# A change to a kernel

A Trainium2 kernel in Tile for eight cores. Each change is traced through the code before it is run; then its result is given, and at the end why.

## The inputs

From the reference program:

~~~python
D_MODEL = 1024
BATCH = 1
SEQ = 128
DEPTH = 2
DEC_BATCH = 1
DEC_SEQ = 512
PAST_LEN = 128
GRID_W = 64
HEAD_DIM = 64
N_HEADS = 8
N_KV_HEADS = 2
GROUP = N_HEADS // N_KV_HEADS
ATTN_W = N_HEADS * HEAD_DIM
KV_W = N_KV_HEADS * HEAD_DIM
WINDOW = 128
BLOCK = 128
HY_W = 512
FILT_EMB = 33
FILT_BANDS = (FILT_EMB - 1) // 2
FILT_HIDDEN = 64
D_FF = 2816
CONV_W = 3
ROPE_BASE = 10000.0
LN_EPS = 1e-5
DEEPNORM_ALPHA = (2 * DEPTH) ** 0.25
DEEPNORM_BETA = (8 * DEPTH) ** -0.25
IN_COLS = ATTN_W + 2 * KV_W + 3 * HY_W + 2 * D_MODEL
SPLITS = [ATTN_W, ATTN_W + KV_W, ATTN_W + 2 * KV_W, ATTN_W + 2 * KV_W + 3 * HY_W,
          ATTN_W + 2 * KV_W + 3 * HY_W + D_MODEL]
kernel_name = 'hybrid_dit_swa_hyena_deepnorm_step'
~~~

The reference program's inputs, by name, type and shape, before any split over the cores:

~~~text
x_prompt: bfloat16 [1, 128, 1024]
x_sample: bfloat16 [1, 512, 1024]
cache_k: bfloat16 [1, 2, 128, 2, 64]
cache_v: bfloat16 [1, 2, 128, 2, 64]
c: bfloat16 [1, 1024]
c_ctx: bfloat16 [1024]
w_ada: bfloat16 [2, 1024, 6144]
b_ada: bfloat16 [2, 6144]
w_in: bfloat16 [2, 1024, 4352]
attn_sink: bfloat16 [2, 8]
hy_conv_w: bfloat16 [2, 3, 1536]
hy_conv_b: bfloat16 [2, 1536]
filt_w1: bfloat16 [2, 33, 64]
filt_b1: bfloat16 [2, 64]
filt_freq1: bfloat16 [2, 64]
filt_w2: bfloat16 [2, 64, 64]
filt_b2: bfloat16 [2, 64]
filt_freq2: bfloat16 [2, 64]
filt_w3: bfloat16 [2, 64, 1024]
hy_bias: bfloat16 [2, 512]
w_pa: bfloat16 [2, 512, 1024]
w_pb: bfloat16 [2, 512, 1024]
w_out: bfloat16 [2, 1024, 1024]
ln1_g: bfloat16 [2, 1024]
ln1_b: bfloat16 [2, 1024]
w_up: bfloat16 [2, 1024, 5632]
ffn_conv_w: bfloat16 [2, 3, 2816]
ffn_conv_b: bfloat16 [2, 2816]
w_down: bfloat16 [2, 2816, 1024]
ln2_g: bfloat16 [2, 1024]
ln2_b: bfloat16 [2, 1024]
~~~

## The kernel

This version passes the check below. Parts that the changes do not touch are left out, as marked.

~~~python
import math
import numpy as np
import concourse.bass as bass
from concourse import mybir
BF = mybir.dt.bfloat16
F32 = mybir.dt.float32
I32 = mybir.dt.int32
AF = mybir.ActivationFunctionType
OP = mybir.AluOpType
AX = mybir.AxisListType
import ml_dtypes
BF_NP = ml_dtypes.bfloat16
# ... lines 13 to 37 left out
def _tables():
# ... lines 39 to 70 left out
    C, S = dft(512)
# ... lines 72 to 101 left out
def segs(c0, c1):
    out = []
    if c0 < 128:
        out.append((c0, min(c1, 128), 1))
    if c1 > 128:
        out.append((max(c0, 128), c1, 0))
# ... lines 108 to 110 left out
def lntiles(c0, c1):
    t = list(range(c0, c1 - 127, 128))
    if t[-1] + 128 < c1:
        t.append(c1 - 128)
    return t
def kernel(tc, ins, outs):
# ... lines 117 to 120 left out
    mm_ = nc.tensor.matmul
    V = nc.vector
    S = nc.scalar
# ... lines 124 to 126 left out
    with es:
        P1 = es.enter_context(tc.sbuf_pool(name="p1", bufs=1))
        P2 = es.enter_context(tc.sbuf_pool(name="p2", bufs=2))
        PW = es.enter_context(tc.sbuf_pool(name="pw", bufs=1))
        PA = es.enter_context(tc.sbuf_pool(name="pa", bufs=2))
        PS = es.enter_context(tc.psum_pool(name="ps", bufs=1))
        def psum(tag, dt=F32, w=512):
            return PS.tile([128, w], dt, name="ps_" + tag, tag="ps", bufs=8)
# ... lines 135 to 140 left out
        def loads_after(inst):
            gate_on[0] = inst
# ... lines 143 to 151 left out
        def load_ada(l, s):
            t = PA.tile([128, 8, 128], BF, name="ada", tag="ada")
            dma(t[:], ins["w_ada"][l].rearrange("(k p) n -> p k n", p=128)[:, :, bass.ds(pid * 128 + s * 1024, 128)])
            ada_t[l, s] = t
        load_ada(0, 1)
        load_ada(0, 0)
# ... lines 158 to 199 left out
        for l in range(2):
# ... lines 201 to 203 left out
            fw.append((w1b, w2b, w3))
        def load_filt(l):
            w1b, w2b, w3 = fw[l]
            dma(w1b[:], ins["filt_w1"][l])
            for h in (0, 64):
                dma(w2b[h:h + 64], ins["filt_w2"][l])
                dma(w3[h:h + 64], ins["filt_w3"][l].rearrange("k (d c) -> k d c", d=2)[:, :, bass.ds(pid * 64, 64)])
# ... lines 211 to 229 left out
        tp = psum("sm", BF, 1024)
# ... lines 231 to 235 left out
        V.tensor_tensor(out=cT[:, 2:4, :], in0=cF[:], in1=cT[:, 0:2, :], op=OP.subtract)
        vt = P1.tile([128, 72], F32, name="vt")
        vta = P1.tile([128, 12], F32, name="vta")
        tp = psum("sm", BF, 1024)
# ... lines 240 to 242 left out
        def vec_filt():
            tp = psum("sm", BF, 1024)
            nc.tensor.transpose(tp[:, 0:8], vbf[:], ident[0:8, 0:8])
            V.tensor_copy(vtf[:], tp[:, 0:8])
        def vec_a():
            tp = psum("sm", BF, 1024)
# ... lines 249 to 252 left out
        def vec_b():
            tp = psum("sm", BF, 1024)
# ... lines 255 to 260 left out
        def ada_chunk(l, s):
            ps = psum("sm")
            for k in range(8):
                mm_(ps[:, 0:4], ada_t[l, s][:, k, :], cT[:, :, k], start=k == 0, stop=k == 7)
            b = vta[:, 2 * s + l:2 * s + l + 1]
            add, mul = (1.0, None) if s in (1, 4) else (0.0, 0.5 if s == 2 else None)
            lo = P2.tile([128, 2], F32, name="alo", tag="alo")
            V.tensor_scalar(out=lo[:], in0=ps[:, 2:4], scalar1=b, scalar2=add, op0=OP.add, op1=OP.add)
            V.tensor_tensor(out=modv[l][:, s, :], in0=ps[:, 0:2], in1=lo[:], op=OP.add)
# ... lines 270 to 272 left out
        def affine(l, which_ln, lm, ssc, ssh):
# ... lines 274 to 276 left out
            V.scalar_tensor_tensor(out=t[:, 1, :], in0=modv[lm][:, ssc, :], scalar=vcol(b, l), in1=modv[lm][:, ssh, :],
                                   op0=OP.mult, op1=OP.add)
# ... lines 279 to 284 left out
            gather(eab[l, which_ln][:], o[:])
        crt = {}
        def corr(l, which_ln, W, nc_):
            h = nc_ // 2
            cp = P1.tile([4, nc_], BF, name=f"crp{l}{which_ln}", tag="crp")
            cs = P1.tile([4, nc_], BF, name=f"crs{l}{which_ln}", tag="crs")
            E = eab[l, which_ln]
            for q in range(2):
                ps = psum("at")
                for k in range(8):
                    mm_(ps[0:40, :h], E[:, k, :], W[:, k, q * h:(q + 1) * h], start=k == 0, stop=k == 7)
                S.copy(cp[:, q * h:(q + 1) * h], ps[0:4, :h])
                V.tensor_copy(cs[:, q * h:(q + 1) * h], ps[32:36, :h])
            crt[l, which_ln] = (cs, cp)
        def corr_mm(ps, p, key, o, c0, c1):
            sg = segs(c0, c1)
            for i, (s0, s1, w) in enumerate(sg):
                mm_(ps[0:p, s0 - c0:s1 - c0], crt[key][w][:, o:o + p], lnr["rw"][c0][:, s0 - c0:s1 - c0], start=False, stop=True, skip_group_check=True)
# ... lines 303 to 305 left out
        ax = P2.tile([128, 640], F32, name="ax", tag="ax")
        xp = psum("mm", BF, 1024)
# ... lines 308 to 311 left out
        h_sb = P2.tile([128, 640], BF, name="h", tag="h")
        for c0, c1, w in segs(0, 640):
            V.tensor_scalar(out=h_sb[:, c0:c1], in0=xp[:, c0:c1], scalar1=modv[0][:, 1, w:w + 1],
                            scalar2=modv[0][:, 0, w:w + 1], op0=OP.mult, op1=OP.add)
        hmod = S.mul(ax[:], xp[:, 0:640], ALPHA)
        load_filt(0)
# ... lines 318 to 320 left out
        e2 = P1.tile([128, 8, 640], BF, name="e2")
# ... lines 322 to 324 left out
        est = [[P1.tile([128, 8, 10], F32, name=f"est{a}{b}") for b in range(2)] for a in range(2)]
# ... lines 326 to 328 left out
        def gather(dst, src, pattern="R p f -> S p R f", mode="repeat"):
            cc, sems = cc_box
            s = sems.pop(0)
            inc = cc.remote_dma_broadcast_einops(dst, src, remote_sem=s, **{mode: pattern})
            cc.wait_inc(s, inc, acquire=[dst])
# ... lines 334 to 343 left out
        def filt_prep(l):
            w1b, w2b, w3 = fw[l]
            w1f = P1.tile([33, 64], F32, name=f"w1f{l}", tag="w1f")
            V.tensor_copy(w1f[:], w1b[:])
            w2f = P1.tile([128, 64], F32, name=f"w2f{l}", tag="w2f")
            V.tensor_copy(w2f[:], w2b[:])
            fq = P1.tile([128, 4], F32, name=f"fq{l}", tag="fq")
            for a in range(2):
                V.tensor_scalar(out=fq[:, 2 * a:2 * a + 1], in0=vtf[:, 2 + 4 * a + l:3 + 4 * a + l], scalar1=1.0 / (2 * math.pi),
                                scalar2=None, op0=OP.mult)
                V.tensor_tensor(out=fq[:, 2 * a + 1:2 * a + 2], in0=fq[:, 2 * a:2 * a + 1], in1=vtf[:, 4 * a + l:4 * a + l + 1],
                                op=OP.mult)
            fst[l] = (w1f, w2f, fq)
        def filt_mlp(l, a):
            w1f, w2f, fq = fst[l][0:3]
            M = 1.5 * 2.0 ** 23
            ps = psum("mm")
            for h in range(2):
                if a == 0:
                    mm_(ps[h * 64:(h + 1) * 64, 0:384], w1f[:], cst["feats"][:, h * 384:(h + 1) * 384], start=True, stop=True)
                else:
                    mm_(ps[h * 64:(h + 1) * 64, 0:384], w2f[h * 64:(h + 1) * 64, :], fst[l][3][h * 64:(h + 1) * 64, :], start=True, stop=True)
            u = P2.tile([128, 512], F32, name="fu", tag="t1", bufs=3)
            V.tensor_scalar(out=u[:, :384], in0=ps[:, :384], scalar1=fq[:, 2 * a:2 * a + 1],
                            scalar2=fq[:, 2 * a + 1:2 * a + 2], op0=OP.mult, op1=OP.add)
            rn = P2.tile([128, 512], F32, name="frn", tag="t2", bufs=1)
            V.tensor_scalar(out=rn[:, :384], in0=u[:, :384], scalar1=M, scalar2=None, op0=OP.add)
            V.scalar_tensor_tensor(out=u[:, :384], in0=rn[:, :384], scalar=-M, in1=u[:, :384], op0=OP.add, op1=OP.subtract)
            h = P1.tile([128, 384], F32 if a == 0 else BF, name=f"fh{a}", tag="u2" if a == 0 else "fh1")
            S.activation(h[:], u[:, :384], AF.Sin, scale=-2 * math.pi)
            fst[l] = fst[l] + (h,)
        def filt_w3(l):
            h2 = fst[l][4]
            hw = P1.tile([128, 5, 128], F32, name="fhw", tag="pt")
            psA = psum("mm")
            psB = psum("mm")
            w3v = fw[l][2][:].rearrange("k d c -> k (d c)")
            for q in range(5):
                h, c = divmod(q * 128, 384)
                o = psB[:, c:c + 128] if h else psA[:, c:c + 128]
                mm_(o, h2[h * 64:(h + 1) * 64, c:c + 128], w3v[h * 64:(h + 1) * 64], start=True, stop=True)
            wv = cst["win"]
            V.tensor_tensor(out=hw[:, 0:3, :], in0=psA[:, 0:384].rearrange("p (a b) -> p a b", a=3), in1=wv[:, 0:3, :], op=OP.mult)
            V.tensor_tensor(out=hw[:, 3:5, :], in0=psB[:, 0:256].rearrange("p (a b) -> p a b", a=2), in1=wv[:, 3:5, :], op=OP.mult)
            for i in (0, 1):
                V.tensor_tensor(out=hw[0:1, i, 0:64], in0=hw[0:1, i, 0:64], in1=hyb[:, l, :], op=OP.add)
            hsd = P1.tile([128, 2, 5, 64], BF, name="fhsd", tag="fhsd")
            V.tensor_tensor(out=hsd[:, 0], in0=hw[:, :, 0:64], in1=hw[:, :, 64:128], op=OP.add)
            V.tensor_tensor(out=hsd[:, 1], in0=hw[:, :, 64:128], in1=hw[:, :, 0:64], op=OP.subtract)
            fst[l] = hsd
        def filt_dft(l):
            hsd = fst[l]
            ps = psum("mm")
            D = cst["dft"]
            for cs in range(2):
                for j in range(4):
                    o = cs * 256 + j * 64
                    for i in range(4):
                        mm_(ps[:, o:o + 64], D[:, cs, i, j * 128:(j + 1) * 128], hsd[:, cs, 1 + i, :], start=i == 0, stop=i == 3)
# ... lines 403 to 406 left out
            ps = psum("mm")
            Dp = cst["dftp"]
            for cs in range(2):
                mm_(ps[:, cs * 64:cs * 64 + 64], Dp[:, cs, :], hsd[:, cs, 0, :], start=True, stop=True)
# ... lines 411 to 420 left out
        def ctx_fin(l, t):
            ck, cv = t
            ps = psum("sm", BF, 1024)
            nc.tensor.transpose(ps[0:64, 0:128], ck[:], ident[:])
            ckT = P1.tile([64, 128], BF, name=f"ckT{l}")
            V.tensor_copy(ckT[:], ps[0:64, 0:128])
            return ckT, cv
        def load_pab(l):
            t = PW.tile([128, 8, 128], BF, name="wpab", tag="wpab")
            dma(t[0:64], ins["w_pa"][l].rearrange("(k p) n -> p k n", p=64))
            dma(t[64:128], ins["w_pb"][l].rearrange("(k p) n -> p k n", p=64))
            t2 = PW.tile([128, 8, 128], BF, name="wout", tag="wout")
            dma(t2[:], ins["w_out"][l].rearrange("(k p) n -> p k n", p=128))
            return t, t2
        def load_up(l):
            t = PW.tile([128, 8, 704], BF, name="wup", tag="wup")
# ... lines 437 to 446 stand in the diff
            return sq
        def ln_stats(yf, parts, eslot):
            ps = psum("at")
            tl = [(t, sq, c0) for sq, c0, c1 in parts for t in lntiles(c0, c1)]
            m = len(tl)
            for i, (t, sq, c0) in enumerate(tl):
                mm_(ps[:, i:i + 1], yf[:, t:t + 128], onesdf[:], start=True, stop=True)
            for i, (t, sq, c0) in enumerate(tl):
                mm_(ps[:, m + i:m + i + 1], sq[:, t - c0:t - c0 + 128], onesd[:], start=True, stop=True)
            st = P2.tile([128, 10], F32, name="st", tag="st")
            S.copy(st[:, 0:2 * m], ps[:, 0:2 * m])
            gather(eslot[:, :, 0:2 * m], st[:, 0:2 * m])
# ... lines 459 to 465 stand in the diff
            sc = P2.tile([128, 5, 4], BF, name="lsc", tag="lsc")
            V.scalar_tensor_tensor(out=sqm, in0=mu, scalar=-1.0, in1=mu, op0=OP.mult, op1=OP.mult)
            V.tensor_copy(sc[:, 0:m, 0], mu)
            V.tensor_tensor(out=ve, in0=sqm, in1=sm[:, m:2 * m], op=OP.add)
            V.tensor_scalar(out=ve, in0=ve, scalar1=0.0, scalar2=EPS, op0=OP.max, op1=OP.add)
            wi = P2.tile([128, 5], I32, name="lwi", tag="lwi")
            V.tensor_scalar(out=wi[:, 0:m], in0=ve.bitcast(I32), scalar1=1, scalar2=None, op0=OP.logical_shift_right)
            V.tensor_scalar(out=y0.bitcast(I32), in0=wi[:, 0:m], scalar1=-1.0, scalar2=float(0x5F3759DF), op0=OP.mult, op1=OP.add)
            V.tensor_tensor(out=q, in0=y0, in1=y0, op=OP.mult)
            V.tensor_scalar(out=ys, in0=y0, scalar1=0.375, scalar2=None, op0=OP.mult)
            V.tensor_tensor(out=w1, in0=q, in1=ve, op=OP.mult)
            V.scalar_tensor_tensor(out=q, in0=w1, scalar=-10.0 / 3.0, in1=w1, op0=OP.add, op1=OP.mult)
            V.scalar_tensor_tensor(out=r, in0=q, scalar=5.0, in1=ys, op0=OP.add, op1=OP.mult)
            V.tensor_copy(sc[:, 0:m, 2], r)
            V.tensor_tensor(out=sc[:, 0:m, 1], in0=ve, in1=r, op=OP.mult)
            V.tensor_tensor(out=sc[:, 0:m, 3], in0=r, in1=sc[:, 0:m, 2], op=OP.subtract)
            return sc
        def ln_rows(sc, ranges):
# ... lines 484 to 486 left out
            pt = psum("at", BF, 1024)
            for i, t in enumerate(tl):
                nc.tensor.transpose(pt[0:4, i * 128:(i + 1) * 128], sc[:, i, :], ident[:])
            rw = P2.tile([4, 640], BF, name="rw", tag="rw")
# ... lines 491 to 496 left out
        def ln_rows2(t):
            rw, c0, ranges = t
            for r0, r1 in ranges:
                pr = psum("at")
                mm_(pr[:, :r1 - r0], cst["sel"][:, 0, :], rw[:, r0 - c0:r1 - c0], start=True, stop=True)
                S.copy(rbc[:, r0:r1], pr[:, :r1 - r0])
                lnr["rw"][r0] = rw[:, r0 - c0:r1 - c0]
        def ln_apply(yf, c0, c1, eng=None):
            n = c1 - c0
            pm = psum("at")
            mm_(pm[:, :n], cst["sel"][:, 1, :], lnr["rw"][c0], start=True, stop=True)
            t1 = P2.tile([128, 512], F32, name="t1", tag="t1", bufs=3)
# ... lines 509 to 517 left out
        layer_w = {}
        marks = {}
        ipp = {}
        def ip_mm(l, ci, j, B):
            c0, c1 = DCH[ci]
            n = c1 - c0
            src = e1[l]
            W = win_t[l]
            ps = psum("mm")
            for k in range(8):
                i = mm_(ps[:, :n], W[:, k, j * 128:(j + 1) * 128], src[:, k, c0:c1], start=k == 0, stop=k == 7)
                marks.setdefault(("in", l), i)
                if j == 3:
                    marks.setdefault(("gate", l), i)
            ipp[ci, j] = ps
        def ip_ev(l, ci, j, B):
            c0, c1 = DCH[ci]
            n = c1 - c0
            ps = ipp[ci, j]
# ... lines 537 to 545 left out
            if j == 0:
                ev(B["kq"][:, c0:c1], 0, 128, c0, c1, 0)
                for s0, s1, w in segs(c0, c1):
# ... lines 549 to 553 left out
                    if l:
                        cr = P2.tile([128, 260], F32, name="cr", tag="cr", bufs=1)
                        nc.gpsimd.tensor_tensor(out=cr[:, :ns], in0=cos, in1=rbc[:, s0:s1], op=OP.mult)
                        cos = cr[:, :ns]
                    pr = psum("at")
                    mm_(pr[:, :ns], cst["rot"][:], B["kq"][:, s0:s1], start=True, stop=True)
                    ta = P2.tile([128, 512], F32, name="ra", tag="t1", bufs=3)
                    V.tensor_tensor(out=ta[:, :ns], in0=ps[:, s0 - c0:s1 - c0], in1=cos, op=OP.mult)
                    tb = P2.tile([128, 512], F32, name="rb", tag="t2", bufs=1)
                    V.tensor_tensor(out=tb[:, :ns], in0=pr[:, :ns], in1=cst["sin"][:, s0 - 128:s1 - 128], op=OP.mult)
                    V.tensor_tensor(out=B["k"][:, s0:s1], in0=ta[0:64, :ns], in1=tb[0:64, :ns], op=OP.add)
                    nc.gpsimd.tensor_tensor(out=B["q"][:, s0:s1], in0=ta[64:128, :ns], in1=tb[64:128, :ns], op=OP.add)
# ... lines 566 to 572 left out
            else:
                src = ps[:, :n]
                if l:
                    t = P2.tile([128, 512], F32, name="gt", tag="t1", bufs=3)
# ... lines 577 to 580 left out
        def ip(l, ci, j, B):
            ip_mm(l, ci, j, B)
            ip_ev(l, ci, j, B)
        cwt = [None, None]
        def conv_diags(l):
            t = P1.tile([128, 6, 128], BF, name="cw", tag="cw")
            for r in range(3):
                nc.gpsimd.tensor_scalar(out=t[:, r, :], in0=ident[:], scalar1=vcol(r, l), scalar2=None, op0=OP.mult)
                nc.gpsimd.tensor_scalar(out=t[0:64, 3 + r, 0:64], in0=ident[0:64, 0:64], scalar1=vcol(4 + r, l, 0, 64), scalar2=None, op0=OP.mult)
            cwt[l] = t
        def conv(l, B, c0, c1):
            n = c1 - c0
            t = cwt[l]
            p1 = psum("mm")
            p2 = psum("mm")
            for s0, s1, w in segs(c0, c1):
                a = zc(s0)
                m = s1 - s0
                for r in range(3):
                    mm_(p1[:, s0 - c0:s1 - c0], t[:, r, :], zb1[:, a + r - 1:a + r - 1 + m], start=r == 0, stop=r == 2)
                for r in range(3):
                    mm_(p2[0:64, s0 - c0:s1 - c0], t[0:64, 3 + r, 0:64], zb2[:, a + r - 1:a + r - 1 + m], start=r == 0, stop=r == 2)
            S.activation(B["xx"][:, c0:c1], p1[:, :n], AF.Identity, bias=vcol(3, l))
            V.scalar_tensor_tensor(out=B["uv"][0:64, c0:c1], in0=p2[0:64, :n], scalar=vcol(7, l, 0, 64), in1=B["xx"][0:64, c0:c1],
                                   op0=OP.add, op1=OP.mult)
        def uv_trans(l, B, b0, b1):
            tp = psum("at", BF, 1024)
# ... lines 608 to 612 left out
        def hy_dft(l, B, sample):
            nf = 4 if sample else 1
            wd = nf * 64
            ps = psum("at")
            for cs in range(2):
                for j in range(nf):
                    o = cs * wd + j * 64
                    for i in range(nf):
                        lhs = cst["dft"][:, cs, i, j * 128:(j + 1) * 128] if sample else cst["dftp"][:, cs, :]
                        mm_(ps[:, o:o + 64], lhs, B["uvT"][:, (1 if sample else 0) + i, 0:64], start=i == 0, stop=i == nf - 1)
            hst[sample] = ps
        def hy_prod(l, B, sample):
# ... lines 625 to 628 left out
            p1 = P2.tile([128, 512], F32, name="hp1", tag="t1", bufs=3)
            p2 = P2.tile([128, 512], F32, name="hp2", tag="t2", bufs=1)
# ... lines 631 to 633 left out
            V.tensor_tensor(out=yf[:, 0, :wd], in0=p1[:, :wd], in1=p1[:, wd:2 * wd], op=OP.add)
            V.tensor_tensor(out=yf[:, 1, :wd], in0=p2[:, wd:2 * wd], in1=p2[:, :wd], op=OP.subtract)
            hst[sample] = yf
        def hy_idft_mm(l, B, sample):
            nf = 4 if sample else 1
            n = 512 if sample else 128
            yf = hst[sample]
            py = psum("mm")
            for cs in range(2):
                for j in range(nf):
                    rhs = cst["idft"][:, cs, j, :] if sample else cst["dftp"][:, 2 + cs, :]
                    mm_(py[64:128, :n], yf[:, cs, j * 64:(j + 1) * 64], rhs, start=(cs == 0 and j == 0), stop=(cs == 1 and j == nf - 1))
            hst[sample] = py
        def hy_out(l, B, sample):
            n = 512 if sample else 128
            c0 = 128 if sample else 0
            py = hst[sample]
            V.tensor_tensor(out=B["ah"][64:128, c0:c0 + n], in0=B["xx"][64:128, c0:c0 + n], in1=py[64:128, :n], op=OP.mult)
        def att_scores(l, B, bs):
            ckT, cv = layer_w[l]["ctx"]
            st = []
            for b in bs:
                ps = psum("mm")
                if b < 0:
                    nk = 1
                    mm_(ps[:, 0:128], B["q"][:, 0:128], B["kq"][0:64, 0:128], start=True, stop=True)
                    vs = [B["uvT"][:, 0, 64:128]]
                else:
                    q = B["q"][:, 128 + b * 128:256 + b * 128]
                    lo, hi = max(b - 1, 0), min(b + 2, 4)
                    nk = 1 + hi - lo
                    first = True
                    if b > 0:
                        mm_(ps[:, 128:256], ident[:], cst["mask"][:, 0:128], start=True, stop=False, skip_group_check=True)
                        first = False
                    if b < 3:
                        mm_(ps[:, (nk - 1) * 128:nk * 128], ident[:], cst["mask"][:, 128:256], start=first, stop=False, skip_group_check=True)
                    mm_(ps[:, 0:128], q, ckT[:], start=False, stop=False, skip_group_check=True)
                    mm_(ps[:, 128:nk * 128], q, B["k"][:, 128 + lo * 128:128 + hi * 128], start=False, stop=True, skip_group_check=True)
# ... lines 673 to 679 stand in the diff
            for i, (b, ps, w, vs, _) in enumerate(st):
# ... lines 681 to 689 stand in the diff
            return sm
        def att_norm(st, sm):
            nb = len(st)
            V.tensor_tensor(out=sm[:, 4, 0:nb], in0=sm[:, 2, 0:nb], in1=sm[:, 3, 0:nb], op=OP.add)
            V.reciprocal(sm[:, 5, 0:nb], sm[:, 4, 0:nb])
            D = P2.tile([128, 2, 128], BF, name="ad", tag="ad")
# ... lines 696 to 703 stand in the diff
                for t in range(w // 128):
                    mm_(pt[:, t * 128:(t + 1) * 128], e[:, t * 128:(t + 1) * 128], D[:, i, :], start=True, stop=True)
                p = P2.tile([128, 512], BF, name="apt", tag="apt")
                if i == 0:
                    S.copy(p[:, :w], pt[:, :w])
# ... lines 709 to 718 stand in the diff
            tp = psum("sm", BF, 1024)
            nc.tensor.transpose(tp[:, 0:64], B["kq"][0:64, 0:128], ident[0:64, 0:64])
            kvt = P2.tile([128, 128], BF, name="kvt", tag="kvt")
            V.tensor_copy(kvt[:, 0:64], tp[:, 0:64])
            V.tensor_copy(kvt[:, 64:128], B["uvT"][:, 0, 64:128])
            B["kvt"] = kvt
        def kv_out(l, B):
            gather(ekv[:], B["kvt"][:])
            for r in (0, 4):
                nc.sync.dma_start(out=outs[2][0, l, :, r // 4, :], in_=ekv[:, r, 0:64])
                nc.sync.dma_start(out=outs[3][0, l, :, r // 4, :], in_=ekv[:, r, 64:128])
        def proj(l, B, ci):
            c0, c1 = UCH[ci]
            n = c1 - c0
            wpab, wout = layer_w[l]["pab"]
# ... lines 734 to 740 stand in the diff
            V.scalar_tensor_tensor(out=ta[:, :n], in0=B["g"][:, 0, c0:c1], scalar=1.0, in1=pa[:, :n], op0=OP.add, op1=OP.mult)
            V.scalar_tensor_tensor(out=tb[:, :n], in0=B["g"][:, 1, c0:c1], scalar=1.0, in1=pb[:, :n], op0=OP.add, op1=OP.mult)
            V.tensor_tensor(out=B["mg"][:, c0:c1], in0=ta[:, :n], in1=tb[:, :n], op=OP.add)
            gather(e3[:, :, c0:c1], B["mg"][:, c0:c1])
        def out_mm(l, B, ci):
            c0, c1 = UCH[ci]
            n = c1 - c0
            wpab, wout = layer_w[l]["pab"]
            po = psum("mm")
            for r in range(8):
                mm_(po[:, :n], wout[:, r, :], e3[:, r, c0:c1], start=r == 0, stop=r == 7)
            for s0, s1, w in segs(c0, c1):
                V.scalar_tensor_tensor(out=B["ax"][:, s0:s1], in0=po[:, s0 - c0:s1 - c0], scalar=modv[l][:, 2, w:w + 1],
                                       in1=B["ax"][:, s0:s1], op0=OP.mult, op1=OP.add)
            scale_a(B["ax"], c0, c1, ab[l, 1], B["h2"])
            gather(e4[:, :, c0:c1], B["h2"][:, c0:c1])
            return ln_sq(B["ax"], c0, c1), c0, c1
        def out_fin(l, B, ci):
            c0, c1 = UCH[ci]
            n = c1 - c0
            t1 = ln_apply(B["ax"], c0, c1, nc.gpsimd)
            S.activation(B["ax2"][:, c0:c1], t1[:, :n], AF.Identity, scale=agb[:, 0 + l:1 + l], bias=agb[:, 2 + l:3 + l])
        upp = {}
# ... lines 764 to 770 stand in the diff
                for k in range(8):
                    x = mm_(ps[0:p, :n], wup[:, k, w * 352 + i * 128:w * 352 + i * 128 + p], e4[:, k, c0:c1], start=k == 0, stop=k == 7)
                    marks.setdefault(("up", l), x)
                upp[ci, i, w] = ps
        cvs = {}
        def up_e1(l, B, ci, i):
            c0, c1 = UCH[ci]
            d0, d1 = DCH[ci]
            n = c1 - c0
            p = 128 if i < 2 else 96
            ps, pv = upp[ci, i, 0], upp[ci, i, 1]
# ... lines 782 to 786 left out
            val = B["val"][i]
            S.copy(val[0:p, c0:c1], pv[0:p, :n])
            cvt = P2.tile([128, 512], F32, name="cvt", tag="t1", bufs=3)
# ... lines 790 to 794 left out
            cvs[ci, i] = cvt
            nc.gpsimd.tensor_tensor(out=val[0:p, c0:c1], in0=val[0:p, c0:c1], in1=rbc[0:p, c0:c1], op=OP.mult)
        def up_e2(l, B, ci, i):
            d0, d1 = DCH[ci]
            p = 128 if i < 2 else 96
            cvt = cvs[ci, i]
            for s0, s1, w in segs(d0, d1):
# ... lines 802 to 804 left out
                V.scalar_tensor_tensor(out=o, in0=zg[i][0:p, a - 1:a - 1 + m], scalar=vcol(8 + 3 * i, l, 0, p), in1=o, op0=OP.mult, op1=OP.add)
                V.scalar_tensor_tensor(out=o, in0=zg[i][0:p, a + 1:a + 1 + m], scalar=vcol(10 + 3 * i, l, 0, p), in1=o, op0=OP.mult, op1=OP.add)
            ge = P2.tile([128, 384], BF, name="ge", tag="ge")
            S.activation(ge[0:p, :d1 - d0], cvt[0:p, :d1 - d0], AF.Gelu)
            cvs[ci, i] = ge
        def up_e3(l, B, ci, i):
            d0, d1 = DCH[ci]
            p = 128 if i < 2 else 96
            V.tensor_tensor(out=B["u2"][0:p, i, d0:d1], in0=cvs[ci, i][0:p, :d1 - d0], in1=B["val"][i][0:p, d0:d1], op=OP.mult)
# ... lines 814 to 820 stand in the diff
                    p = 128 if i < 2 else 96
                    mm_(ps[:, :n], wdn[0:p, i, d * 128:(d + 1) * 128], B["u2"][0:p, i, c0:c1], start=i == 0, stop=i == 2)
                if d % 2:
                    V.tensor_copy(B["pt"][:, d, c0:c1], ps[:, :n])
                else:
                    S.copy(B["pt"][:, d, c0:c1], ps[:, :n])
            if ds[-1] == 7:
                gather(e5[:, :, c0:c1], B["pt"][:, :, c0:c1], "R p S f -> S p R f", "rearrange")
        def post_mm(l, B, ci):
            c0, c1 = DCH[ci]
            n = c1 - c0
            ps = psum("mm")
            for r in range(8):
                mm_(ps[:, :n], ident[:], e5[:, r, c0:c1], start=r == 0, stop=r == 7)
            for s0, s1, w in segs(c0, c1):
                V.scalar_tensor_tensor(out=B["ax2"][:, s0:s1], in0=ps[:, s0 - c0:s1 - c0], scalar=modv[l][:, 5, w:w + 1],
                                       in1=B["ax2"][:, s0:s1], op0=OP.mult, op1=OP.add)
            if l == 0:
                scale_a(B["ax2"], c0, c1, ab[l, 2], B["hn"])
                gather(e1[1][:, :, c0:c1], B["hn"][:, c0:c1])
            postq[ci] = ln_sq(B["ax2"], c0, c1), c0, c1
        postq = {}
        def post_st(l, B, ci):
            ln_stats(B["ax2"], [postq[ci]], est[1][ci])
        def post_fin(l, B, ci, last):
            c0, c1 = DCH[ci]
# ... lines 847 to 850 left out
            else:
                o = B["fo"]
                V.tensor_scalar(out=o[:, c0:c1], in0=t1[:, :n], scalar1=vcol(22, l), scalar2=vcol(23, l), op0=OP.mult, op1=OP.add)
                i0 = (c0 + 127) // 128 if ci == 0 else DCH[0][1] // 128
                i1 = c1 // 128
                m = i1 - i0
                tp = psum("mm", BF, 1024)
                for i in range(m):
                    nc.tensor.transpose(tp[:, i * 128:(i + 1) * 128], o[:, (i0 + i) * 128:(i0 + i + 1) * 128], ident[:])
                ot = P2.tile([128, 4, 128], BF, name="ot", tag="ot", bufs=1)
                V.tensor_copy(ot[:, 0:m, :], tp[:, :m * 128].rearrange("p (a b) -> p a b", b=128))
                eo = e1[0][:].rearrange("p a b -> p (a b)").rearrange("p (i r d) -> p i r d", r=8, d=128)
                gather(eo[:, i0:i0 + m], ot[:, 0:m, :], "R p i d -> S p i R d")
# ... lines 864 to 866 left out
        def bufs_for(l, ax_t):
# ... lines 868 to 875 left out
            B["ah"] = P1.tile([128, 640], BF, name="ah", tag="ah")
            B["mg"] = P1.tile([128, 640], BF, name="mg", tag="kq")
            B["fo"] = P1.tile([128, 640], BF, name="fo", tag="kq")
            B["h2"] = P2.tile([128, 640], BF, name="h2", tag="h")
            B["hn"] = P2.tile([128, 640], BF, name="hn", tag="h")
            B["u2"] = P1.tile([128, 3, 640], BF, name="u2", tag="u2")
            B["val"] = [P1.tile([128, 640], BF, name=f"val{i}", tag=f"val{i}") for i in range(3)]
            B["pt"] = P1.tile([128, 8, 640], BF, name="pt", tag="pt")
            B["ax"] = ax_t
            B["ax2"] = P2.tile([128, 640], F32, name="ax2", tag="ax")
            if l == 0:
                B["axn"] = P2.tile([128, 640], F32, name="axn", tag="ax")
            return B
        def warm(n):
            ps = psum("at")
# ... lines 891 to 945 stand in the diff
            up_e1(l, B, 0, 0)
            up_mm(l, B, 0, 2)
            up_e1(l, B, 0, 1)
            up_e2(l, B, 0, 0)
            up_e1(l, B, 0, 2)
            up_mm(l, B, 1, 0)
            up_e2(l, B, 0, 1)
# ... lines 953 to 960 left out
            down(l, B, 0)
            out_fin(l, B, 0)
            up_mm(l, B, 1, 2)
            up_e2(l, B, 1, 1)
            up_e1(l, B, 1, 2)
            up_e3(l, B, 1, 0)
            out_fin(l, B, 1)
# ... lines 968 to 975 stand in the diff
            down(l, B, 1, range(4, 8))
        ET = mybir.EngineType
        order = es.enter_context(tc.manual_schedule(engines={ET.PE, ET.DVE, ET.Activation, ET.Pool, ET.SP}))
        with tc.collective(replica_groups=ALL, sems=24,
                           shared_outs=[t[:] for t in (e1[0], e1[1], e2, e3, e4, e5, ekv)] + [t[:] for a in est for t in a] + [t[:] for t in eab.values()]) as cc:
            cc_box[0] = cc
            cc_box[1] = list(cc.sems)
            for c0, c1 in DCH:
                gather(e1[0][:, :, c0:c1], h_sb[:, c0:c1])
            loads_after(hmod)
# ... lines 986 to 990 left out
            load_const("dft", [128, 2, 4, 512], tabs["dft"][:, :, :, :])
            ctx0 = load_ctx(0)
            load_const("dftp", [128, 4, 128], tabs["dftp"][:, :, :])
            load_const("mask", [128, 256], tabs["mask"][:, :])
            load_ada(0, 3)
            load_ada(0, 4)
            load_const("idft", [128, 2, 4, 512], tabs["idft"][:, :, :, :])
# ... lines 998 to 1010 stand in the diff
            ip(0, 1, 2, B0)
            ip(0, 1, 1, B0)
            conv(0, B0, 0, 382)
            conv(0, B0, 382, 640)
            filt_w3(0)
# ... lines 1016 to 1022 stand in the diff
            filt_dft(0)
            def f0c():
                vec_b()
# ... lines 1026 to 1060 stand in the diff
            corr(0, 2, win_t[1], 640)
            post_mm(0, B0, 1)
            rw = ln_rows(sc, DCH[0:1])
            ip_mm(1, 0, 2, B1)
            post_st(0, B0, 1)
            ln_rows2(rw)
            ip_ev(1, 0, 2, B1)
            ip(1, 0, 1, B1)
            ip_mm(1, 0, 0, B1)
# ... lines 1070 to 1085 stand in the diff
        with tc.collective(replica_groups=ALL, sems=24,
                           shared_outs=[t[:] for t in (e1[0], e2, e3, e4, e5, ekv)] + [t[:] for a in est for t in a]) as cc:
            cc_box[0] = cc
            cc_box[1] = list(cc.sems)
            def g1a():
                post_fin(0, B0, 0, False)
                post_fin(0, B0, 1, False)
            ip_mm(1, 1, 2, B1)
            ip_mm(1, 1, 1, B1)
            rw = ln_rows(scB, DCH[1:2])
            ip_mm(1, 1, 0, B1)
            ln_rows2(rw)
            ip_ev(1, 1, 2, B1)
            ip_ev(1, 1, 1, B1)
            uv_trans(1, B1, 0, 2)
            sp1 = att_scores(1, B1, [-1])
            conv(1, B1, 382, 640)
            ip_ev(1, 1, 0, B1)
            ip(1, 0, 4, B1)
            uv_trans(1, B1, 2, 5)
            front3(1, B1, {}, sp1)
            back(1, B1, {"e": f1e, "a": g1a})
            sc = ln_chain(3, est[1][0])
            post_mm(1, B1, 1)
            rw = ln_rows(sc, DCH[0:1])
            ln_rows2(rw)
            post_st(1, B1, 1)
            post_fin(1, B1, 0, True)
            sc = ln_chain(3, est[1][1])
            rw = ln_rows(sc, DCH[1:2])
            ln_rows2(rw)
            post_fin(1, B1, 1, True)
~~~

## The check

Each version is built for the chip and then run in the instruction-level simulator with its race detector on. The run must end, and the outputs must be finite and agree with the reference within bounds. A version can fail by a data race, a semaphore race, a deadlock, NaN or inf, wrong values, a read of memory that it has not written, or a refusal by the build. The simulator fills memory that was never written with NaN and refuses most reads of bytes that still belong to an earlier tile. Tile gives a tile its slot at its first write; tiles of one tag take their slots in the order in which the code first writes them, while other ready work may be reordered; a deadlock over slots is found when the kernel is built.

## Change 1, to the kernel above

~~~diff
--- before.py
+++ after.py
@@ -437,10 +437,12 @@
             src = ins["w_up"][l].rearrange("(k p) n -> p k n", p=128)
             dma(t[:, :, 0:352], src[:, :, bass.ds(pid * 352, 352)])
             dma(t[:, :, 352:704], src[:, :, bass.ds(pid * 352 + 2816, 352)])
+            return t
+        def load_dn(l):
             t2 = PW.tile([128, 3, 1024], BF, name="wdn", tag="wdn")
             dma(t2[:, 0:2, :], ins["w_down"][l][0:256].rearrange("(k p) n -> p k n", p=128))
             dma(t2[0:96, 2, :], ins["w_down"][l][256:352])
-            return t, t2
+            return t2
         def ln_sq(yf, c0, c1):
             sq = P2.tile([128, 384], BF, name="sq", tag="sq")
             S.activation(sq[:, :c1 - c0], yf[:, c0:c1], AF.Square)
@@ -459,7 +461,7 @@
         lnr = {"rw": {}}
         def ln_chain(m, eslot):
             sm = P2.tile([128, 10], F32, name="lsm", tag="lsm")
-            V.tensor_reduce(out=sm[:, 0:2 * m], in_=eslot[:, :, 0:2 * m].rearrange("p r f -> p f r"), axis=AX.X, op=OP.add)
+            marks["chain"] = V.tensor_reduce(out=sm[:, 0:2 * m], in_=eslot[:, :, 0:2 * m].rearrange("p r f -> p f r"), axis=AX.X, op=OP.add)
             mu = sm[:, 0:m]
             w = P2.tile([128, 7, 5], F32, name="lw", tag="lw")
             sqm, ve, w1, y0, r, q, ys = (w[:, a, 0:m] for a in range(7))
@@ -673,7 +675,6 @@
                     vs = [cv[:]] + [B["uvT"][:, 1 + t, 64:128] for t in range(lo, hi)]
                 st.append([b, ps, nk * 128, vs, None])
             return st
-        aec = [0]
         def att_soft(l, st):
             nb = len(st)
             sm = P2.tile([128, 6, 4], F32, name="asm", tag="asm", bufs=4)
@@ -681,9 +682,11 @@
                 V.tensor_reduce(out=sm[:, 0, i:i + 1], in_=ps[:, :w], axis=AX.X, op=OP.max)
                 V.tensor_scalar(out=sm[:, 1, i:i + 1], in0=sm[:, 0, i:i + 1], scalar1=-0.125, scalar2=sinkf[:, l:l + 1], op0=OP.mult, op1=OP.min)
             for i, (b, ps, w, vs, _) in enumerate(st):
-                k = aec[0] % 4
-                e = P2.tile([128, 512], BF, name="ae", tag="h") if k == 3 else P1.tile([128, 512], BF, name="ae", tag=f"val{k}")
-                aec[0] += 1
+                k = b
+                if b < 0:
+                    e = P2.tile([128, 384], BF, name="ae", tag="ge")
+                else:
+                    e = P2.tile([128, 512], BF, name="ae", tag="h") if k == 3 else P1.tile([128, 512], BF, name="ae", tag=f"val{k}")
                 S.activation(e[:, :w], ps[:, :w], AF.Exp, scale=0.125, bias=sm[:, 1, i:i + 1], accum_out=sm[:, 2, i:i + 1])
                 st[i][4] = e
             S.activation(sm[:, 3, 0:nb], sm[:, 1, 0:nb], AF.Exp, bias=sinkp[:, l:l + 1])
@@ -696,8 +699,7 @@
             for i in range(nb):
                 V.tensor_scalar(out=D[:, i, :], in0=ident[:], scalar1=sm[:, 5, i:i + 1], scalar2=None, op0=OP.mult)
             return D
-        def att_pv(l, B, st, D):
-            po = psum("at")
+        def att_pt(st, D):
             pts = []
             for i, (b, ps, w, vs, e) in enumerate(st):
                 pt = psum("at")
@@ -709,10 +711,13 @@
                 else:
                     V.tensor_copy(p[:, :w], pt[:, :w])
                 pts.append(p)
+            return pts
+        def att_po(l, B, st, pts):
+            po = psum("at")
             for i, (b, ps, w, vs, e) in enumerate(st):
                 nk = w // 128
                 for t in range(nk):
-                    mm_(po[0:64, i * 128:(i + 1) * 128], vs[t], pts[i][:, t * 128:(t + 1) * 128], start=t == 0, stop=t == nk - 1)
+                    x = mm_(po[0:64, i * 128:(i + 1) * 128], vs[t], pts[i][:, t * 128:(t + 1) * 128], start=t == 0, stop=t == nk - 1)
             o = 128 + st[0][0] * 128
             V.tensor_copy(B["ah"][0:64, o:o + len(st) * 128], po[0:64, 0:len(st) * 128])
         def kv_prep(l, B):
@@ -734,7 +739,7 @@
             pa = psum("mm")
             pb = psum("mm")
             for r in range(8):
-                mm_(pa[:, :n], wpab[0:64, r, :], e2[0:64, r, c0:c1], start=r == 0, stop=r == 7)
+                marks["proj", l, ci] = mm_(pa[:, :n], wpab[0:64, r, :], e2[0:64, r, c0:c1], start=r == 0, stop=r == 7)
                 mm_(pb[:, :n], wpab[64:128, r, :], e2[64:128, r, c0:c1], start=r == 0, stop=r == 7)
             ta = P2.tile([128, 512], F32, name="ma", tag="t1", bufs=3)
             tb = P2.tile([128, 512], F32, name="mb", tag="t2", bufs=1)
@@ -764,7 +769,7 @@
         def up_mm(l, B, ci, i, which=(0, 1)):
             c0, c1 = UCH[ci]
             n = c1 - c0
-            wup, wdn = layer_w[l]["up"]
+            wup, wdn = layer_w[l]["up"], layer_w[l].get("dn")
             p = 128 if i < 2 else 96
             for w in which:
                 ps = psum("mm")
@@ -814,7 +819,7 @@
         def down(l, B, ci, ds=range(8)):
             c0, c1 = DCH[ci]
             n = c1 - c0
-            wup, wdn = layer_w[l]["up"]
+            wup, wdn = layer_w[l]["up"], layer_w[l].get("dn")
             for d in ds:
                 ps = psum("at")
                 for i in range(3):
@@ -891,55 +896,69 @@
             for i in range(n):
                 mm_(ps[:], ident[:], cst["dft"][:, 0, 0, :], start=True, stop=True)
         def front3(l, B, h, sp):
+            gi = iter([(0, 3), (0, 4)] if l == 0 else [])
+            gate = []
+            def g_mm():
+                for a in gi:
+                    ip_mm(l, a[0], a[1], B)
+                    gate.append(a)
+                    break
+            def g_ev():
+                while gate:
+                    a = gate.pop(0)
+                    ip_ev(l, a[0], a[1], B)
             hy_dft(l, B, False)
             hy_dft(l, B, True)
             mp = att_soft(l, sp)
             s01 = att_scores(l, B, [0, 1])
             hy_prod(l, B, False)
+            dp = att_norm(sp, mp)
             hy_prod(l, B, True)
             s23 = att_scores(l, B, [2, 3])
+            pp = att_pt(sp, dp)
+            g_mm()
             m01 = att_soft(l, s01)
-            if l == 0:
-                ip_mm(l, 0, 3, B)
+            att_po(l, B, sp, pp)
+            hy_idft_mm(l, B, False)
+            hy_idft_mm(l, B, True)
             m23 = att_soft(l, s23)
+            g_ev()
+            d01 = att_norm(s01, m01)
+            p01 = att_pt(s01, d01)
+            hy_out(l, B, False)
+            hy_out(l, B, True)
+            g_mm()
+            att_po(l, B, s01, p01)
+            gather(e2[:, :, 0:384], B["ah"][:, 0:384])
+            d23 = att_norm(s23, m23)
+            p23 = att_pt(s23, d23)
+            ip_mm(l, 1, 3, B)
+            att_po(l, B, s23, p23)
+            gather(e2[:, :, 384:640], B["ah"][:, 384:640])
+            g_ev()
+            ip_ev(l, 1, 3, B)
             if "c" in h:
                 h["c"]()
-            hy_idft_mm(l, B, False)
-            hy_idft_mm(l, B, True)
-            dp = att_norm(sp, mp)
-            att_pv(l, B, sp, dp)
-            if l == 0:
-                ip_ev(l, 0, 3, B)
-                ip_mm(l, 0, 4, B)
-            d01 = att_norm(s01, m01)
-            hy_out(l, B, False)
-            hy_out(l, B, True)
-            att_pv(l, B, s01, d01)
-            gather(e2[:, :, 0:384], B["ah"][:, 0:384])
-            if l == 0:
-                ip_ev(l, 0, 4, B)
-            ip_mm(l, 1, 3, B)
-            d23 = att_norm(s23, m23)
-            att_pv(l, B, s23, d23)
-            gather(e2[:, :, 384:640], B["ah"][:, 384:640])
-            ip_ev(l, 1, 3, B)
             ip(l, 1, 4, B)
         def back(l, B, h):
             run = lambda k: h[k]() if k in h else None
             proj(l, B, 0)
             proj(l, B, 1)
+            run("p")
             kv_prep(l, B)
+            corr(l, 1, layer_w[l]["up"], 704)
             run("e")
-            corr(l, 1, layer_w[l]["up"][0], 704)
+            q0 = out_mm(l, B, 0)
             run("a")
-            q0 = out_mm(l, B, 0)
             q1 = out_mm(l, B, 1)
             ln_stats(B["ax"], [q0, q1], est[0][0])
             run("b")
+            warm(5 if l else 3)
             sc = ln_chain(5, est[0][0])
             up_mm(l, B, 0, 0)
             run("c")
             up_mm(l, B, 0, 1, (0,))
+            run("k")
             rw = ln_rows(sc, UCH)
             up_mm(l, B, 0, 1, (1,))
             ln_rows2(rw)
@@ -968,8 +987,8 @@
             up_e3(l, B, 1, 1)
             up_e2(l, B, 1, 2)
             kv_out(l, B)
+            post_mm(l, B, 0)
             run("d")
-            post_mm(l, B, 0)
             up_e3(l, B, 1, 2)
             down(l, B, 1, range(4))
             post_st(l, B, 0)
@@ -998,13 +1017,14 @@
             load_win_b(0, win_t[0])
             load_const("sel", [4, 2, 128], tabs["sel"][:, :, :])
             pab0 = load_pab(0)
+            up0 = load_up(0)
             vec_filt()
             vec_a()
             filt_prep(0)
             filt_mlp(0, 0)
             B0 = bufs_for(0, ax)
+            conv_diags(0)
             vectors_b()
-            conv_diags(0)
             ip(0, 0, 2, B0)
             ip(0, 0, 1, B0)
             filt_mlp(0, 1)
@@ -1016,7 +1036,7 @@
             ip_mm(0, 0, 0, B0)
             ip_mm(0, 1, 0, B0)
             uv_trans(0, B0, 0, 5)
-            layer_w[0] = {"ctx": ctx_fin(0, ctx0), "pab": pab0}
+            layer_w[0] = {"ctx": ctx_fin(0, ctx0), "pab": pab0, "up": up0}
             ip_ev(0, 0, 0, B0)
             ip_ev(0, 1, 0, B0)
             sp0 = att_scores(0, B0, [-1])
@@ -1026,35 +1046,37 @@
                 ada_chunk(0, 3)
                 ada_chunk(0, 4)
                 affine(0, 1, 0, 4, 3)
+            def f0p():
+                loads_after(marks["proj", 0, 0])
                 load_ada(0, 2)
+                load_filt(1)
                 load_ada(0, 5)
-                loads_after(marks["gate", 0])
-                layer_w[0]["up"] = load_up(0)
-                load_filt(1)
             def f0e():
+                filt_prep(1)
+                filt_mlp(1, 0)
                 ada_chunk(0, 2)
                 ada_chunk(0, 5)
-                load_ada(1, 1)
-                load_ada(1, 0)
-                filt_prep(1)
-                filt_mlp(1, 0)
             front3(0, B0, {"c": f0c}, sp0)
             def f0k():
                 loads_after(marks["up", 0])
+                load_ada(1, 1)
+                load_ada(1, 0)
+                layer_w[0]["dn"] = load_dn(0)
                 win_t[1] = load_win_a(1)
                 load_win_r(1, win_t[1])
                 load_win_b(1, win_t[1])
                 box.append(load_ctx(1))
                 load_ada(1, 3)
                 load_ada(1, 4)
-            def f0l():
+            def f0a():
                 ada_chunk(1, 1)
                 ada_chunk(1, 0)
                 affine(0, 2, 1, 1, 0)
+            def f0l():
                 filt_dft(1)
                 conv_diags(1)
             box = []
-            back(0, B0, {"e": f0e, "a": lambda: filt_mlp(1, 1), "b": lambda: filt_w3(1), "c": f0k, "d": f0l})
+            back(0, B0, {"p": f0p, "e": f0e, "k": f0a, "a": lambda: filt_mlp(1, 1), "b": lambda: filt_w3(1), "c": f0k, "d": f0l})
             ctx1 = box[0]
             B1 = bufs_for(1, B0["axn"])
             sc = ln_chain(3, est[1][0])
@@ -1070,16 +1092,17 @@
             conv(1, B1, 0, 382)
             ip_ev(1, 0, 0, B1)
             layer_w[1] = {"ctx": ctx_fin(1, ctx1)}
-            loads_after(marks["in", 1])
+            scB = ln_chain(3, est[1][1])
+            loads_after(marks["chain"])
             layer_w[1]["pab"] = load_pab(1)
             layer_w[1]["up"] = load_up(1)
+            layer_w[1]["dn"] = load_dn(1)
             ada_chunk(1, 3)
             ada_chunk(1, 4)
             affine(1, 1, 1, 4, 3)
             load_ada(1, 2)
             load_ada(1, 5)
             ip(1, 0, 3, B1)
-            scB = ln_chain(3, est[1][1])
             def f1e():
                 ada_chunk(1, 2)
                 ada_chunk(1, 5)
~~~

### Trace

1. The diff, hunk by hunk.
- `load_up` returns only `wup`; new `load_dn` fills tag `wdn`.
- `ln_chain` records `marks["chain"]`.
- `att_soft`: the `aec` counter goes; `e` is chosen by block (`ge` for b < 0, `val0..2`, `h` for 3).
- `att_pv` splits into `att_pt` (PSUM `pt`, tag `apt`) and `att_po` (PSUM `po`, `ah`).
- `proj` records a mark; `up_mm` and `down` fetch `wup` and `wdn` separately.
- `front3` is reordered, with gate closures `g_mm` and `g_ev`.
- `back`: hook "p" added, `corr` before "e", `out_mm(l, B, 0)` before hook "a", a `warm` call, hook "k", `post_mm(l, B, 0)` before "d".
- Prologue: `up0` loaded early, `conv_diags(0)` before `vectors_b()`.
- Layer 0 hooks are rearranged; in layer 1 `scB` comes earlier and the loads gate on it.

2. Weights. `corr(l, 1, layer_w[l]["up"], 704)` now receives a tile, as `load_up` returns `t`. Layer 0 has `"up": up0` in `layer_w[0]` before `front3`. `layer_w[0]["dn"]` is set in `f0k`, hook "c", and the first `down(l, B, 0)` comes after it. `marks["up", 0]` exists by then, since `up_mm(l, B, 0, 0)` precedes "c". Layer 1 loads both before `back(1, ...)`. Tags `wup` and `wdn` have one slot each, and layer 0's readers are all issued before layer 1's loads. This closes.

3. `e` tiles. Does one hold a slot that a later tile needs too soon? With b = -1 a `[128, 384]` tile holds w = 128 columns. Blocks 0, 1, 2 take `val0`, `val1`, `val2`; block 3 takes `h`, at most 4*128 = 512 columns in a 640-column slot. Readers are the matmuls in `att_pt`, all in `front3`; `B["val"]` and `ge` are next written in `up_e1` and `up_e2`. In layer 1 the previous holders were read in `up_e3` of layer 0. Nothing overlaps.

4. `apt` has two slots. `pp` takes one tile, read by `att_po(l, B, sp, pp)`; `p01` takes two, the second reusing the first's slot after that read; `p23` takes two after `att_po` of `s01`. The `ad` tiles `dp`, `d01`, `d23` rotate likewise. No cycle.

5. PSUM in `front3`, eight slots, layer 0. `sp` is 1; the two `hy_dft` tiles make 3; `att_soft` of `sp` frees 1, leaving 2; `s01` makes 4; the `hy_prod` pair leaves 2; `s23` makes 4; `att_pt` needs a fifth briefly; `g_mm` makes 5; `m01` leaves 3; `att_po` makes 4 briefly; two `hy_idft_mm` make 5; `m23` leaves 3; `g_ev` leaves 2; `hy_out` leaves 0 once `p01` is done. Two tiles of `p01` above 2 give 4. Eight suffice.

6. Contents of `ah`. `gather(e2[:, :, 0:384], ...)` needs rows 0:64 from `att_po` of `sp` (0:128) and `s01` (128:384), and rows 64:128 from both `hy_out` calls. All stand above it. In layer 1 `gi` is empty; `ip(1, 0, 3, B1)` and `ip(1, 0, 4, B1)` stand outside. Closed.

7. `ada` has two slots. `load_ada(0, 2)` and `(0, 5)` in `f0p` follow `ada_chunk(0, 3)` and `(0, 4)` in `f0c`. `(1, 1)` and `(1, 0)` in `f0k` follow `ada_chunk(0, 2)` and `(0, 5)` in `f0e`. `(1, 3)` waits for `ada_chunk(1, 1)` in `f0a`, whose own load was issued earlier. `affine(0, 2, 1, 1, 0)` in "k" precedes `post_mm(0, ...)`, which uses `ab[0, 2]`. No wait loops back.

8. Filters. `filt_prep(1)` follows `load_filt(1)`; `filt_mlp(1, 0)` in "e" puts its `h` in tag `u2`, read by `filt_mlp(1, 1)` in "a", before `up_e3` writes `u2`. In layer 0, moving `out_mm(l, B, 0)` above "a" touches neither. Good.

9. `conv_diags(0)` before `vectors_b()`: it reads `vcol(r, 0)` and `vcol(4 + r, 0)`. The bodies of `vectors_b`, `vec_a` and `vcol` are left out, so the printed lines do not decide it.

10. `warm` writes a PSUM bank that nothing reads; its matmuls stay on TensorE, and MATMULs complete in program order by the Trainium skill's TensorE page. Harmless.

11. Hook "a" in layer 1. Call: `back(1, B1, {"e": f1e, "a": g1a})`, where `g1a` runs `post_fin(0, B0, 0, False)` and `post_fin(0, B0, 1, False)`. The order was `run("a")`, then `q0 = out_mm(l, B, 0)`. It is now `q0 = out_mm(l, B, 0)`, then `run("a")`. What does `out_mm(1, B1, 0)` read? `V.scalar_tensor_tensor(out=B["ax"][:, s0:s1], ..., in1=B["ax"][:, s0:s1], ...)`.

12. Who writes `B1["ax"]` before that? `B1 = bufs_for(1, B0["axn"])` and `B["ax"] = ax_t`, so it is `B0["axn"]`, made in `bufs_for(0, ...)` by a bare `P2.tile(..., tag="ax")`. No printed line writes `axn`. Its natural writer is the non-last branch of `post_fin` (lines 847-850, left out), since `post_fin(0, ...)` finishes layer 0's last norm and its last branch writes `fo` instead. Both layer 0 calls of `post_fin` sit in `g1a`, nowhere else. Could `f1e` or `proj` supply the bytes? The former's printed lines are `ada_chunk(1, 2)` and `(1, 5)`; the latter writes `mg`.

13. Consequence. For columns `UCH[0]`, layer 1's VectorE op is the first instruction to touch `axn`, and it reads it as `in1`. Its slot in tag `ax` (two slots: layer 0's `ax` and `ax2` came first) holds layer 0's `ax` bytes. The read therefore meets bytes of an earlier tile, unwritten under the new name. The code's order makes this certain, as both `post_fin` calls stand behind `out_mm(1, B1, 0)`. Layer 0 is unaffected, its `ax` being filled by `hmod`.

14. Weighing. Steps 2 to 8 and 10 close; step 9 stays undecided by the print. Step 13 is met on every schedule. Later `post_fin` would also overwrite the updated residual, but the refused read should come first. The forecast is a read of memory not yet written for its tile.

Verdict before the run: it reads memory that it has not written, or goes out of bounds (chance of passing: 4 in 100).

### Result

The version read memory that it had not written, or went out of bounds.

~~~text
concourse.bass_interp.WorkerFailure: Worker process crashed during simulation: 1 (exit code 1)
Worker 1 raised RuntimeError: Attempt to read data for sbuf tensor axn_351 (id: 100) accessed memory that's potentially conflicting with
- ax_169 (line 306, id: 35)
~~~

## Trying a fix

Steps 11 to 13 found this fault. The message's axn_351 is their `axn`, read by `out_mm(1, B1, 0)` before `g1a`; the conflicting tile, ax_169, is layer 0's `ax` from tag `ax`. Layer 1 needs both `post_fin` calls earlier; putting them in hook "e" leaves layer 0's new order intact.

~~~diff
--- before.py
+++ after.py
@@ -1128,5 +1128,5 @@
             uv_trans(1, B1, 2, 5)
             front3(1, B1, {}, sp1)
-            back(1, B1, {"e": f1e, "a": g1a})
+            back(1, B1, {"e": lambda: (f1e(), g1a())})
             sc = ln_chain(3, est[1][0])
             post_mm(1, B1, 1)
~~~

`g1a` now stands after `corr` and before the first `out_mm`, so `axn` is likely written in full before its read, and layer 0's `ax2` is read before layer 1's takes its slot. The `rw` tiles and `rbc` are still those of `DCH`. The number of gathers stays the same. The crash came in layer 1, so layer 0 largely ran; a cross-core race or a fault in the later layer 1 code could still show. Chance of passing: 86 in 100.

The patched version passed the check.

The pass confirms that `g1a` in hook "e" puts the needed writes before `out_mm(1, B1, 0)`; the patched version was not run on a chip. The patch cures the fault. It gives up only layer 1's order of `out_mm` ahead of `g1a`, which the data forbid. Layer 0 keeps its new order, and its hook "a" runs `filt_mlp(1, 1)`, so no second place needs mending. The writer of `axn` rests on left-out lines, as "likely" says.

## Why change 1 failed

The deciding rule comes from the check's statement: most reads of bytes that still belong to an earlier tile are refused, and a VectorE operand such as `in1` here is among them. For such a read a tile must therefore be written under its own name first, whatever its slot still holds.

Before the change `run("a")` stood above `q0 = out_mm(l, B, 0)`, and that order alone protected the read.

A chip would be harmed: by the code's order layer 0's `ax` bytes would enter the residual in place of the new value (not run).

The trace in hindsight. The forecast was right, and steps 11 to 13 decided it. The non-last branch of `post_fin` as writer of `axn` rested on left-out lines, as step 12 said; the pass of the patched version agrees with it.

Step 5 holds on a recount. After `att_po` of `sp` is evacuated three slots remain live, two of `s23` and one of the gate, so the two `hy_idft_mm` make 5. The peak over what the step counts is 5 of eight.

The last remark of step 3 fits `val0..2` and `ge` only. In layer 1 the earlier holders of tag `h` are layer 0's `h2` and `hn`, which `up_e3` does not read; gathers send them. That did not matter here.

Step 9 stayed undecided; the pass of the patched version, which keeps `conv_diags(0)` before `vectors_b()`, settles that doubt.

To carry over. When a change moves a hook across a call in a routine shared by layers, expand every layer's hook table and check that each tile the call reads is still written first.
